# Two kinds of transformer block, each at depth two, 512 tokens

A Trainium2 kernel in Tile, and a series of changes to it. Each change is traced through the code, then its result is given.

The kernel emits four layers, two from `first()` (attention branches with gates) and two from `second()` (Fourier mixing, attention, convolution), over 512 tokens of width 1024. Most products run as `mm3`, three TensorE matmuls over hi and lo parts that `split` makes on ScalarE with VectorE or GpSimd. While the program is built, `Order` keeps a model clock: generators in `E.q` supply matmul steps, callbacks in `E.heap` issue the transposes and splits that must follow an evacuation, and `attend` interleaves scores, turns and values of the attention units. Tiles come from pools by tag: 20 slots of g4, 17 of g2, `NW` = 5 pairs of whi and wlo, and PSUM banks by `BANKS`. Tile adds the semaphores from the order in which the instructions are issued, so a read must be issued after the write that it needs.

## The inputs

The reference program's inputs, by name, type and shape:

~~~text
x: float32 [1, 512, 1024]
mem: float32 [1, 256, 1024]
positions: int32 [1, 512]
w_in: float32 [2, 1024, 2912]
rel_bias: float32 [2, 4, 257]
mla_q_norm: float32 [2, 192]
w_uq: float32 [2, 192, 384]
mla_kv_norm: float32 [2, 128]
w_ukv: float32 [2, 128, 512]
swa_sinks: float32 [2, 4]
w_mem_kv: float32 [2, 1024, 512]
w_out: float32 [2, 1024, 1024]
ln_gain: float32 [2, 1024]
ln_bias: float32 [2, 1024]
norm1_2: float32 [2, 1024]
w_in_2: float32 [2, 1024, 1280]
w_fourier_2: float32 [2, 512, 512]
b_fourier_2: float32 [2, 512]
q_norm_2: float32 [2, 64]
k_norm_2: float32 [2, 64]
sink_2: float32 [2, 8]
g_fourier_out_2: float32 [2, 512]
g_attn_out_2: float32 [2, 512]
w_o_2: float32 [2, 1024, 1024]
norm2_2: float32 [2, 1024]
w_up_2: float32 [2, 1024, 5632]
conv_w_2: float32 [2, 3, 5632]
conv_b_2: float32 [2, 5632]
w_down_2: float32 [2, 2816, 1024]
~~~

## The kernel

This version passes the check below. Parts that the changes do not touch are left out, as marked.

~~~python
import heapq
import math
from bisect import insort
from collections import deque
from contextlib import ExitStack
import numpy as np
import concourse.bass as bass
import concourse.tile as tile
from concourse import mybir
F32 = mybir.dt.float32
F32R = mybir.dt.float32r
I32 = mybir.dt.int32
AF = mybir.ActivationFunctionType
OP = mybir.AluOpType
AX = mybir.AxisListType
PSUM = bass.MemoryType.PSUM
D = 1024
S = 512
DEPTH = 2
MEM = 256
PROJ = 2912
FF = 2816
IN2 = 1280
BIG = 3.0e38
MAGIC = 12582912.0
ALPHA = (2.0 * DEPTH) ** 0.25
C_AQ, C_AK, C_AV, C_AG = 0, 256, 512, 768
C_B, C_BG = 1024, 1376
C_CQ, C_CKV, C_CG = 1632, 1888, 2144
C_MQ, C_MG = 2400, 2656
# ... lines 31 to 67 left out
BANKS = dict(g=3, s=2, t=2, o=1)
SEM, SLACK = 230, 700
ROPE_AT = 20000
WINDOW = 5
POOL_EACH = (0, 0, 0, 0)
class Engine:
# ... lines 74 to 82 left out
    def place(self, start, ns):
        self.busy = [b for b in self.busy if b[1] > self.order.now - 20000]
        start = max(start, self.order.now - 20000)
        for b in self.busy:
            if b[0] - start >= ns:
                break
            start = max(start, b[1])
        insort(self.busy, (start, start + ns))
        return start + ns
class Order:
    def __init__(self):
        self.now, self.dep, self.seq, self.heap, self.q = 0.0, 0.0, 0, [], deque()
        self.splits = [0] * 4
        self.banks = {tag: [0.0] * n for tag, n in BANKS.items()}
    def product(self, ns):
        self.now += ns
        self.dep = self.now + SEM
    def issued(self, engine, ns):
        self.dep = engine.place(self.dep, ns) + SEM
    def ahead(self, fn):
        dep, self.dep = self.dep, 0.0
        res = fn()
        self.dep = dep
        return res
    def emptied(self, tag):
        heapq.heapreplace(self.banks[tag], self.dep)
    def push(self, when, fn):
        self.seq += 1
        heapq.heappush(self.heap, (when, self.seq, fn))
    def at(self, delay, fn):
        self.push(self.now + delay, fn)
    def then(self, fn, tag=None):
        def ready():
            if tag and self.banks[tag][0] > self.now:
                self.push(self.banks[tag][0], ready)
            else:
                fn()
        self.push(self.dep + SLACK, ready)
    def due(self):
        while self.heap and self.heap[0][0] <= self.now:
            self.dep, _, fn = heapq.heappop(self.heap)
            fn()
    def add(self, *gens):
        self.q.extend(gens)
    def fill(self):
        while self.q:
            try:
                next(self.q[0])
                return True
            except StopIteration:
                self.q.popleft()
        return False
    def wait(self, until=None):
        if not self.fill():
            if self.heap:
                until = min(self.heap[0][0], until or self.heap[0][0])
            LOG.append((self.now, until - self.now))
            self.now = max(self.now, until)
    def settle(self):
        self.due()
        while self.heap:
            self.wait()
            self.due()
    def drain(self):
        while self.q:
            self.due()
            self.fill()
    def run(self, gen):
        for _ in gen:
            self.due()
    def attend(self, units):
        units, turns, values = deque(units), deque(), deque()
        while units or turns or values:
            self.due()
            times = []
            for queue, tag in ((values, None), (turns, "t"), (units, "s")):
                if not queue or queue is units and len(turns) + len(values) >= WINDOW:
                    continue
                when = max(0 if queue is units else queue[0][0], self.banks[tag][0] if tag else 0)
                if when > self.now:
                    times.append(when)
                    continue
                self.dep = self.now
                if queue is values:
                    queue.popleft()[1]()
                elif queue is turns:
                    _, turn, last = queue.popleft()
                    turn()
                    values.append((self.dep + SLACK, last))
                else:
                    scores, turn, last = queue.popleft()
                    scores()
                    turns.append((self.dep + SLACK, turn, last))
                break
            else:
                self.wait(min(times))
LOG = []
def two_blocks(tc, i, out):
    nc = tc.nc
    E = Order()
    PE, SP = nc.tensor, nc.sync
    ACT = Engine(nc.scalar, E, 50, 0.84)
    DVE = Engine(nc.vector, E, 60, 1.05, {"tensor_scalar": 0.53, "tensor_copy": 0.53, "tensor_tensor_reduce": 0.43})
    POOL = Engine(nc.gpsimd, E, 150, 2.1, {"memset": 1.0, "dma_start": 1.0})
    def dram(name, off, ap):
        t = i[name]
        return bass.AP(tensor=t.tensor, offset=t.offset + off, ap=ap)
    def f(ap):
        return ap.bitcast(F32)
    def cut(pair, fn):
        return fn(pair[0]), fn(pair[1])
    def mm(ps, a, b, start=True, stop=True):
        PE.matmul(ps, a, b, start=start, stop=stop)
        E.product(max(256, ps.shape[1]) / 2.37)
# ... lines 197 to 199 left out
    def mm3(ps, a, b, start=False, stop=False):
        mm(ps, a[0], b[0], start, False)
        mm(ps, a[0], b[1], False, False)
        mm(ps, a[1], b[0], False, stop)
    def pool_sub(dst, a, b):
        POOL.tensor_tensor(dst, a, b, OP.subtract)
    def split(dst, src, scale=None, pool=False):
        hi, lo = dst
        if scale is None:
            ACT.activation(hi, src, AF.Copy)
            if pool:
                pool_sub(lo, src, f(hi))
            else:
                DVE.tensor_tensor(lo, src, f(hi), OP.subtract)
        else:
            if isinstance(scale, float):
                ACT.activation(hi, src, AF.Copy, scale=scale)
            else:
                ACT.activation(hi, src, AF.Identity, scale=scale)
            DVE.scalar_tensor_tensor(lo, src, scale, f(hi), OP.mult, OP.subtract)
    with ExitStack() as top:
        cp = top.enter_context(tc.tile_pool(name="cp", bufs=1))
        xp = top.enter_context(tc.tile_pool(name="xp", bufs=1))
        wp = top.enter_context(tc.tile_pool(name="wp", bufs=1))
        sp = top.enter_context(tc.tile_pool(name="sp", bufs=40))
        pp = top.enter_context(tc.tile_pool(name="pp", bufs=1, space=PSUM))
        bp = top.enter_context(tc.tile_pool(name="bp", bufs=1))
        NW = 5
        def g4(shape, dt, name="g4"):
            return bp.tile(shape, dt, name=name, tag="g4", bufs=NB4)
        def g2(shape, dt, name="g2"):
            return bp.tile(shape, dt, name=name, tag="g2", bufs=NB2)
        def g4p(shape):
            return g4(shape, F32R, "g4h"), g4(shape, F32R, "g4l")
        def g2p(shape):
            return g2(shape, F32R, "g2h"), g2(shape, F32R, "g2l")
        def bank(tag="g"):
            return pp.tile([128, 512], F32, name="bank_" + tag, tag=tag, bufs=BANKS[tag])
        def small(n=4):
            return sp.tile([128, n], F32, name="small", tag="small")
        ident = cp.tile([128, 128], F32, name="ident")
        mhalf = cp.tile([128, 10], F32, name="mhalf")
        POOL.memset(mhalf, -0.5)
        POOL.dma_start(ident, dram("c1", 0, [[944, 128], [1, 128]]))
        def w_raw(pieces, shape):
            raw = wp.tile(shape, F32, name="raw", tag="raw", bufs=2)
            for dst, src in pieces(raw):
                SP.dma_start(dst, src)
            return raw
        def w_tiles(shape):
            return (wp.tile(shape, F32R, name="whi", tag="whi", bufs=NW),
                    wp.tile(shape, F32R, name="wlo", tag="wlo", bufs=NW))
        def w_split(view, shape, kind=0):
            w = w_tiles(shape)
            dst = w
            if len(view.shape) == 4:
                dst = cut(w, lambda a: a.rearrange("p k (a b) -> p k a b", b=view.shape[3]))
            each = POOL_EACH[kind]
            E.splits[kind] += 1
            E.ahead(lambda: split(dst, view, pool=each and E.splits[kind] % each == 0))
            return w
        def cols(name, base, stride, c0, n, k0=0, nk=8):
            return dram(name, base + k0 * 128 * stride + c0, [[stride, 128], [128 * stride, nk], [1, n]])
        def w_cols(name, base, stride, c0, n, k0, nk):
            return w_raw(lambda r: [(r, cols(name, base, stride, c0, n, k0, nk))], [128, nk, n])
        def stat_half(raw, j, kind=1):
            return w_split(raw[:, :, 128 * j:128 * j + 128], [128, 8, 128], kind)
        def nat_weights(name, base, stride, c0, n, nk=8):
            ks = min(nk, 2048 // n // 2 * 2)
            res = []
            for k0 in range(0, nk, ks):
                kn = min(ks, nk - k0)
                raw = w_cols(name, base, stride, c0, n, k0, kn)
                step = max(1, 1024 // n)
                for k1 in range(0, kn, step):
                    m = min(step, kn - k1)
                    w = w_split(raw[:, k1:k1 + m], [128, m, n])
                    res += [cut(w, lambda a, k=k: a[:, k]) for k in range(m)]
            return res
        def g_stat(w, xt, evac, n=512, tag="g"):
            ps = bank(tag)
            for kc in range(8):
                mm3(ps[:, :n], cut(w, lambda a: a[:, kc]), cut(xt(kc), lambda a: a), start=kc == 0, stop=kc == 7)
                yield
            evac(ps)
        def g_nat(ws, xt, n, evac, blocks=range(4)):
            for t in blocks:
                ps = bank()
                for k, w in enumerate(ws):
                    mm3(ps[:, :n], xt(k, t), w, start=k == 0, stop=k == len(ws) - 1)
                    yield
                evac(t, ps[:, :n])
        def rsqrt(dst, src):
            POOL.tensor_tensor(dst, src, mhalf[:, :dst.shape[1]], OP.pow)
        XT = {}
        X = [None] * 4
        dp = top.enter_context(tc.tile_pool(name="dp", bufs=1, space=bass.MemoryType.DRAM))
        def rows(ap, t):
            return bass.AP(tensor=ap.tensor, offset=ap.offset + t * 128 * D, ap=[[D, 128], [1, D]])
        def store_x(t):
            if t == 0:
                XT["d"] = dp.tile([S, D], F32, name="xd", tag="xd", bufs=2)
            SP.dma_start(XT["d"][128 * t:128 * t + 128], X[t])
        def load_x(src=None):
            for t in range(4):
                X[t] = g4([128, D], F32, "x")
                SP.dma_start(X[t], XT["d"][128 * t:128 * t + 128] if src is None else rows(src, t))
        def xt_tiles():
            return tuple(xp.tile([128, 8, S], F32R, name="xt" + n, tag="xt" + n) for n in "hl")
        def new_xt():
            XT["x"] = xt_tiles()
        def xk(kc):
            return cut(XT["x"], lambda a: a[:, kc])
        def xkt(kc, t):
            return cut(XT["x"], lambda a: a[:, kc, 128 * t:128 * t + 128])
        def to_xt(t, src):
# ... lines 316 to 327 left out
        def softmax(p, n, mn, src=None, sink=0):
# ... lines 329 to 331 left out
            DVE.tensor_scalar(p[:, :n], p[:, :n], sm, None, OP.mult)
        def v_tile(blocks, heads):
            return g4([128, blocks, heads, 128], F32R, "v")
        def v_out(v, src, scale=None):
# ... lines 336 to 351 left out
        def first():
# ... lines 353 to 355 left out
            pos_i = bp.tile([128, 4], I32, name="pos_i")
# ... lines 357 to 406 left out
            def rotate(dst, src, cos, sin, nh, d):
# ... lines 408 to 414 left out
                dst(a, b)
            def silu_gate(dst, ps):
                th = g2([128, 512], F32, "th")
                ACT.activation(th, ps, AF.Tanh, scale=0.5)
                DVE.scalar_tensor_tensor(dst, th, 1.0, ps, OP.add, OP.mult)
            def head_out(yt, p, r, o, sg, ys):
                if r == 0:
                    ys[p] = g2([128, 512], F32, "y")
                y = ys[p]
                join(y, o, r, 0.5)
                if r == 1:
# ... lines 426 to 428 left out
                    pool_sub(lo, y, f(hi))
            def causal_units(get_q, get_k, get_v, get_mask, sg, yt):
                units, ys = [], {}
                for p in range(2):
# ... lines 433 to 448 left out
                                def turn():
                                    pr = st["p"]
                                    if k == 0:
                                        pts[half] = g2p([128, 2, 256]) if half == 0 else g4p([128, 4, 256])
                                    split(cut(pts[half], lambda a: a[:, 0:b + 1, 128 * k:128 * k + 128]),
                                          turn_p(pr, n))
                                    E.emptied("t")
# ... lines 456 to 470 left out
                return units
            def mem_units(q, km, vm, sg, yt):
                units, ys = [], {}
                for p in range(2):
# ... lines 475 to 493 left out
                                def turn():
                                    pr = st["p"]
                                    pt = st["pt"] = g2p([128, 2, 256])
                                    tp = bank("t")
                                    for j in range(4):
                                        turn128(tp[:, 128 * j:128 * j + 128], pr[:, 128 * j:128 * j + 128], ident)
                                    split(cut(pt, lambda a: a.rearrange("p j (b q) -> p b j q", b=2)),
                                          tp.rearrange("p (b j q) -> p b j q", b=2, j=2))
                                    E.emptied("t")
# ... lines 503 to 514 left out
            def g_mem_kv(l, res):
# ... lines 516 to 526 left out
                for p in range(2):
                    yield from g_stat(stat_half(rawk, p), lambda kc: cut(mt[kc // 4], lambda a: a[:, kc % 4]),
                                      lambda ps: split(cut(km, lambda a: a[:, p]), ps[:, :256]), n=256)
                vm = v_tile(2, 4)
                ws = nat_weights("w_mem_kv", base, 512, 256, 256)
                yield from g_nat(ws, lambda k, b: cut(mt[k // 4], lambda a: a[:, k % 4, 128 * b:128 * b + 128]), 256,
                                 lambda b, ps: v_out(vm[:, b], ps.rearrange("p (h e) -> p h e", h=4)),
                                 range(2))
                res["km"], res["vm"] = km, vm
            def g_proj(l, c0, evac, pairs=False):
                raw = w_cols("w_in", l * D * PROJ, PROJ, c0, 256, 0, 8)
                v = raw.rearrange("p k (s t e) -> p k t s e", s=2, t=2)
                for p in range(2):
                    w = w_split(v[:, :, p], [128, 8, 128], 1) if pairs else stat_half(raw, p)
                    yield from g_stat(w, xk, lambda ps: evac(p, ps))
            def g_gates(l, c0, res, key, pairs=False):
                sg = res[key] = g4([128, 2, S], F32, "sg")
                yield from g_proj(l, c0, lambda p, ps: silu_gate(sg[:, p], ps), pairs)
            def g_qk(l, c0, scale, res, key):
                q = res[key] = g4p([128, 2, S])
                yield from g_proj(l, c0, lambda p, ps: split(cut(q, lambda a: a[:, p]), ps, scale))
            def g_proj_nat(l, c0, n, evac):
                ws = nat_weights("w_in", l * D * PROJ, PROJ, c0, n)
                yield from g_nat(ws, xkt, n, evac)
            def g_av(l, res):
                va = res["va"] = [v_tile(2, 4) for _ in range(2)]
                yield from g_proj_nat(l, C_AV, 256, lambda t, ps: v_out(
                    va[t // 2][:, t % 2], ps.rearrange("p (h e) -> p h e", h=4)))
            def bias_tile(l, h):
                tt = g2([128, 512], F32, "toep")
                SP.dma_start(tt, dram("rel", (l * 4 + h) * 640 + 1, [[1, 128], [1, 512]]))
                t = g2([128, 512], F32, "nb")
                POOL.tensor_tensor(t, mask_a, tt[:, ::-1], OP.subtract)
                return t
            def out_weights(l, groups):
                ws = []
                for yt, rows in groups:
                    def pieces(r):
                        return [(r[p0:p0 + n], dram("w_out", l * D * D + r0 * D, [[D, n], [kstep * D, 2], [1, D]]))
                                for p0, n, r0, kstep in rows]
                    raw = w_raw(pieces, [128, 2, D])
                    for k in range(2):
                        ws.append((cut(yt, lambda a: a[:, k]), w_split(raw[:, k], [128, D])))
                return ws
            def g_out(ws, t, is_first):
                for h in range(2):
                    ps = bank()
                    for k, (y, w) in enumerate(ws):
                        mm3(ps, cut(y, lambda a: a[:, 128 * t:128 * t + 128]),
                            cut(w, lambda a: a[:, 512 * h:512 * h + 512]), start=k == 0, stop=k == len(ws) - 1)
                        yield
                    xs = X[t][:, 512 * h:512 * h + 512]
                    if is_first:
                        DVE.scalar_tensor_tensor(xs, xs, ALPHA, ps, OP.mult, OP.add)
                    else:
                        DVE.tensor_tensor(xs, xs, ps, OP.add)
            def g_b(l, res):
                gb = g2([128, 320], F32, "gb")
                bcast(gb[:, 0:192], "mla_q_norm", l * 192, 192)
                bcast(gb[:, 192:320], "mla_kv_norm", l * 128, 128)
                ct = res["ct"] = g4p([128, 2, S])
                kvt = res["kvt"] = g2p([128, S])
                kr = res["kr"] = bp.tile([128, 4, 32], F32, name="kr", tag="kr", bufs=1)
                rst = res["rst"] = bp.tile([128, 4, 2], F32, name="rst", tag="rst", bufs=1)
                def evac(t, ps):
                    nat = g2([128, 384], F32, "nat")
                    DVE.tensor_tensor(nat[:, 0:320], ps[:, 0:320], gb, OP.mult)
                    junk = g2([128, 192], F32, "junk")
                    ss = small(2)
                    ACT.activation(junk, ps[:, 0:192], AF.Square, scale=192.0 ** -0.5, accum_out=ss[:, 0:1])
                    ACT.activation(junk[:, 0:128], ps[:, 192:320], AF.Square, scale=128.0 ** -0.5,
                                   accum_out=ss[:, 1:2])
                    DVE.tensor_scalar(ss, ss, 1e-6, None, OP.add)
                    rsqrt(rst[:, t], ss)
                    DVE.tensor_scalar(rst[:, t, 0:1], rst[:, t, 0:1], -(96.0 ** -0.5), None, OP.mult)
                    ACT.activation(nat[:, 320:352], ps[:, 320:352], AF.Copy)
                    rotate(lambda a, b: POOL.tensor_tensor(kr[:, t:t + 1], a, b, OP.add), nat[:, None, 320:352],
                           rope[:, t, 128:160], rope[:, t, 160:192], 1, 32)
                    def late():
                        tp = bank("t")
                        turn128(tp[:, 0:128], nat[:, 0:128], ident)
                        turn128(tp[0:64, 128:256], nat[:, 128:192], ident)
                        turn128(tp[:, 256:384], nat[:, 192:320], ident)
                        q = slice(128 * t, 128 * t + 128)
                        split(cut(ct, lambda a: a[:, 0, q]), tp[:, 0:128])
                        split(cut(ct, lambda a: a[0:64, 1, q]), tp[0:64, 128:256])
                        split(cut(kvt, lambda a: a[:, q]), tp[:, 256:384])
                        E.emptied("t")
                    E.then(late, "t")
                yield from g_proj_nat(l, C_B, 352, evac)
            def g_c(l, res):
                qc = res["qc"] = g4p([128, 2, S])
                kc = res["kc"] = g2p([128, S])
                vc = res["vc"] = v_tile(4, 2)
                def cq_evac(t, ps):
                    nat = g2([128, 4, 64], F32, "natc")
                    ACT.activation(nat.rearrange("p h e -> p (h e)"), ps, AF.Copy, scale=-0.125)
                    ro = g2([128, 2, 2, 64], F32, "ro")
                    rotate(lambda a, b: POOL.tensor_tensor(ro.rearrange("p t s e -> p s t e"),
                                                           a.rearrange("p (s t) e -> p s t e", s=2),
                                                           b.rearrange("p (s t) e -> p s t e", s=2), OP.add),
                           nat, rope[:, t, 0:64], rope[:, t, 64:128], 4, 64)
                    def late():
                        tp = bank("t")
                        for k in range(2):
                            turn128(tp[:, 128 * k:128 * k + 128], ro[:, k].rearrange("p s e -> p (s e)"), ident)
                        split(cut(qc, lambda a: a[:, :, 128 * t:128 * t + 128]),
                              tp[:, 0:256].rearrange("p (k n) -> p k n", k=2))
                        E.emptied("t")
                    E.then(late, "t")
                def ckv_evac(t, ps):
                    nat = g2([128, 2, 64], F32, "natk")
                    ACT.activation(nat.rearrange("p h e -> p (h e)"), ps[:, 0:128], AF.Copy)
                    v_out(vc[:, t], ps[:, 128:256].rearrange("p (h e) -> p h e", h=2))
                    ro = g2([128, 2, 64], F32, "ro")
                    rotate(lambda a, b: POOL.tensor_tensor(ro, a, b, OP.add), nat, rope[:, t, 0:64],
                           rope[:, t, 64:128], 2, 64)
                    def late():
                        tp = bank("t")
                        turn128(tp[:, 0:128], ro.rearrange("p h e -> p (h e)"), ident)
                        split(cut(kc, lambda a: a[:, 128 * t:128 * t + 128]), tp[:, 0:128])
                        E.emptied("t")
                    E.then(late, "t")
                yield from g_proj_nat(l, C_CQ, 256, cq_evac)
                yield from g_proj_nat(l, C_CKV, 256, ckv_evac)
            def sink_units(l, res, yt):
                qc, kc, vc = res["qc"], res["kc"], res["vc"]
                sk, nsk = small(), small()
                bcast(sk, "swa_sinks", l * 4, 4)
                DVE.tensor_scalar(nsk, sk, -1.0, None, OP.mult)
                units, ys = [], {}
                for p in range(2):
                    for r in range(2):
                        pts = {}
                        for b in range(4):
                            def one(p=p, r=r, b=b, pts=pts):
                                h = 2 * r + p
                                n = 128 if b == 0 else 256
                                k0 = 128 * (b + 1) - n
                                st = {}
                                def scores():
                                    s = bank("s")
                                    mm3(s[:, :n], cut(qc, lambda a: a[64 * r:64 * r + 64, p, 128 * b:128 * b + 128]),
                                        cut(kc, lambda a: a[64 * r:64 * r + 64, k0:k0 + n]), start=True, stop=True)
                                    pr = st["p"] = g2([128, 260], F32, "p")
                                    mn = small(1)
                                    POOL.tensor_copy(pr[:, n:n + 1], nsk[:, h:h + 1])
                                    E.product(0)
                                    DVE.tensor_tensor_reduce(pr[:, :n], s[:, :n], mask_c[:, 256 - n:], 1.0,
                                                             nsk[:, h:h + 1], OP.add, OP.min, mn)
                                    E.emptied("s")
                                    softmax(pr, n, mn, sink=1)
                                def turn():
                                    pr = st["p"]
                                    if b == 0:
                                        pts[0] = g4p([128, 8, 128])
                                    j0 = 0 if b == 0 else 2 * b - 1
                                    split(cut(pts[0], lambda a: a[:, j0:2 * b + 1]), turn_p(pr, n))
                                    E.emptied("t")
                                def values():
                                    if b != 3:
                                        return
                                    o = bank("o")
                                    for j in (0, 2, 1, 3):
                                        m = 128 if j == 3 else 256
                                        mm_values(o[:, 128 * j:128 * j + m], vc[:, j, r],
                                                  cut(pts[0], lambda a: a[:, 2 * j:2 * j + m // 128].rearrange(
                                                      "p j q -> p (j q)")), j == 0, j == 3)
                                    head_out(yt, p, r, o, res["sgc"], ys)
                                return scores, turn, values
                            units.append(one())
                return units
            def g_up(l, res):
                ct, kvt, kr, rst = res["ct"], res["kvt"], res["kr"], res["rst"]
                raw = w_raw(lambda r: [(r[:, 0], dram("w_uq", l * 192 * 384, [[384, 128], [1, 384]])),
                                       (r[0:64, 1], dram("w_uq", (l * 192 + 128) * 384, [[384, 64], [1, 384]]))],
                            [128, 2, 384])
                wuq = w_tiles([128, 2, 384])
                split(cut(wuq, lambda a: a[:, 0]), raw[:, 0])
                split(cut(wuq, lambda a: a[0:64, 1]), raw[0:64, 1])
                raw = w_raw(lambda r: [(r, dram("w_ukv", l * 128 * 512, [[512, 128], [1, 512]]))], [128, 512])
                wukv = w_split(raw, [128, 512])
                vb = res["vb"] = [v_tile(2, 4) for _ in range(2)]
                qk = res["qk"] = xt_tiles()
                def late(src, n, q):
                    tp = bank("t")
                    for h in range(4):
                        turn128(tp[0:96, 128 * h:128 * h + 128], src[:, h], ident)
                    split(cut(qk, lambda a: a[0:96, n:n + 4, q]), tp[0:96].rearrange("p (h n) -> p h n", h=4))
                    E.emptied("t")
                for t in range(4):
                    q = slice(128 * t, 128 * t + 128)
                    ps = bank()
                    mm3(ps[:, 0:384], cut(ct, lambda a: a[:, 0, q]), cut(wuq, lambda a: a[:, 0]), start=True)
                    mm3(ps[:, 0:384], cut(ct, lambda a: a[0:64, 1, q]), cut(wuq, lambda a: a[0:64, 1]), stop=True)
                    nq = g2([128, 4, 96], F32, "nq")
                    ACT.activation(nq.rearrange("p h e -> p (h e)"), ps[:, 0:384], AF.Identity, scale=rst[:, t, 0:1])
                    rotate(lambda a, b: POOL.tensor_tensor(nq[:, :, 64:96], a, b, OP.add), nq[:, :, 64:96],
                           rope[:, t, 128:160], rope[:, t, 160:192], 4, 32)
                    E.then(lambda src=nq, q=q: late(src, 0, q), "t")
                    yield
                    ps = bank()
                    mm3(ps, cut(kvt, lambda a: a[:, q]), wukv, start=True, stop=True)
                    nk = g2([128, 4, 96], F32, "nk")
                    pv = ps.rearrange("p (h e) -> p h e", h=4)
                    ACT.activation(nk[:, :, 0:64], pv[:, :, 0:64], AF.Identity, scale=rst[:, t, 1:2])
                    POOL.tensor_copy(nk[:, :, 64:96], kr[:, t:t + 1].to_broadcast([128, 4, 32]))
                    E.then(lambda src=nk, q=q: late(src, 4, q), "t")
                    v_out(vb[t // 2][:, t % 2], pv[:, :, 64:128], rst[:, t, 1:2])
                    yield
            def layer1(l, res, boundary, nxt, gains):
# ... lines 738 to 744 left out
                ytm = g4p([128, 2, S])
                E.add(g_gates(l, C_MG, res, "sgm"), g_qk(l, C_AQ, -0.125, res, "qa"),
                      g_qk(l, C_AK, 1.0, res, "ka"), g_av(l, res))
                for _ in range(8):
# ... lines 749 to 751 left out
                yta = g4p([128, 2, S])
                def rows64(a, h):
                    return a[64 * (h % 2):64 * (h % 2) + 64, h // 2]
                qa, ka, va = res["qa"], res["ka"], res["va"]
                E.add(g_gates(l, C_AG, res, "sga"), g_c(l, res))
                E.attend(causal_units(lambda h, b: cut(qa, lambda a: rows64(a, h)[:, 128 * b:128 * b + 128]),
                                      lambda h, n: cut(ka, lambda a: rows64(a, h)[:, :n]),
                                      lambda j: va[j // 2], bias, lambda: res["sga"], yta))
                E.drain()
                E.add(g_gates(l, C_CG, res, "sgc", True), g_b(l, res), g_gates(l, C_BG, res, "sgb"), g_up(l, res))
                E.settle()
                ytc = g4p([128, 2, S])
                E.attend(sink_units(l, res, ytc))
                E.drain()
                gains()
                ytb = g4p([128, 2, S])
                load_x(i["x"] if l == 0 else None)
                ws = out_weights(l, [(ytm, [(0, 128, 768, 128)]), (yta, [(0, 128, 0, 128)])])
                E.add(*[g_out(ws, t, True) for t in range(4)])
                E.settle()
                qk, vb = res["qk"], res["vb"]
                E.attend(causal_units(lambda h, b: cut(qk, lambda a: a[0:96, h, 128 * b:128 * b + 128]),
                                      lambda h, n: cut(qk, lambda a: a[0:96, 4 + h, :n]),
                                      lambda j: vb[j // 2], lambda h, b: mask_a, lambda: res["sgb"], ytb))
                E.drain()
                ws = out_weights(l, [(ytc, [(0, 64, 512, 64), (64, 64, 640, 64)]), (ytb, [(0, 128, 256, 128)])])
                g = bcast(g4([128, D], F32, "lng"), "ln_gain", l * D, D)
                bb = bcast(g4([128, D], F32, "lnb"), "ln_bias", l * D, D)
                new_xt()
                def norm(t):
                    st6 = sp.tile([128, 2, 6], F32, name="st6", tag="st6", bufs=4)
# ... lines 783 to 820 left out
            def between():
                E.add(g_mem_kv(1, res2))
            def go(t):
                store_x(t)
                E.then(lambda: to_xt(t, X[t]), "t")
# ... lines 826 to 828 left out
        def rms_to_xt(t, gain):
            ss, junk = small(1), g4([128, D], F32, "h")
            ACT.activation(junk, X[t], AF.Square, scale=D ** -0.5, accum_out=ss)
            DVE.tensor_scalar(ss, ss, 1e-6, None, OP.add)
            rsqrt(ss, ss)
            DVE.scalar_tensor_tensor(junk, X[t], ss, gain, OP.mult, OP.mult)
            return lambda: to_xt(t, junk)
        def second():
            ones = cp.tile([128, 1], F32, name="ones")
# ... lines 838 to 895 left out
            def rope_gains(l, res):
                if l == 0:
                    c2 = const["c2"] = g4([128, 896], F32, "c2")
                    POOL.dma_start(c2, dram("c2", 0, [[896, 128], [1, 896]]))
                rope = const["c2"][:, 384:896].rearrange("p (t c) -> p t c", t=4)
                g = g2([128, 4, 64], F32, "hg")
                bcast(g[:, 0], "q_norm_2", l * 64, 64)
                bcast(g[:, 2], "k_norm_2", l * 64, 64)
                DVE.tensor_scalar(g[:, 0], g[:, 0], -0.125, None, OP.mult)
                for c in (0, 2):
                    DVE.tensor_copy(g[:, c + 1].rearrange("p (s e) -> p s e", s=2),
                                    g[:, c].rearrange("p (s e) -> p s e", s=2)[:, ::-1])
                tab = res["tab"] = g4([128, 4, 4, 64], F32, "tab")
                for c in range(4):
                    POOL.tensor_tensor(tab[:, c], rope[:, :, 64 * (c % 2):64 * (c % 2) + 64],
                                       g[:, c, None, :].to_broadcast([128, 4, 64]), OP.mult)
            def g_u(l, res):
                ws = nat_weights("w_in_2", l * D * IN2, IN2, 0, 512)
                u = res["u"] = [g4p([128, 2, S]) for _ in range(2)]
                yield from g_nat(ws, xkt, 512, lambda t, ps: split(cut(u[t // 2], lambda a: a[:, t % 2]), ps))
            def dft_pair(k):
                raw = w_raw(lambda r: [(r, dram("dft", k * 256 * S, [[S, 128], [128 * S, 2], [1, S]]))], [128, 2, S])
                return w_split(raw, [128, 2, S], 3)
            def g_fourier(l, res):
                u = res["u"]
                ft = [dft_pair(k) for k in range(2)]
                big = res["big"] = xt_tiles()
                ab = cut(big, lambda a: a[:, 0:4])
                yf = res["yf"] = cut(big, lambda a: a[:, 4:8])
                def table(c):
                    return cut(ft[c // 2], lambda a: a[:, c % 2])
                for s in range(4):
                    ps = bank()
                    for c in range(4):
                        mm3(ps, cut(u[c // 2], lambda a: a[:, c % 2, 128 * s:128 * s + 128]), table(c),
                            start=c == 0, stop=c == 3)
                        yield
                    split(cut(ab, lambda a: a[:, s]), ps, 1.0 / 512)
                p, q, ny = g4p([128, 2, 258]), g2p([128, 2, 256]), g2p([1, 258])
                for dst, c0, n, m0, m in [(cut(p, lambda a, b=b: a[:, b]), 128 * b, 128, 0, 258) for b in range(2)] + \
                        [(cut(q, lambda a, b=b: a[:, b]), 256 + 128 * b, 128, 256, 256) for b in range(2)] + \
                        [(ny, 256, 1, 0, 258)]:
# ... lines 938 to 957 left out
                gf = small()
                POOL.dma_start(gf, dram("g_fourier_out_2", l * 512, [[1, 128], [128, 4]]))
                sqs = res["sqf"] = g2([128, 512], F32, "sqf")
                for c in range(4):
                    cs = slice(128 * c, 128 * c + 128)
                    pv = bank()
                    for b in range(2):
                        mm3(pv[:, 0:256], cut(wmi, lambda a: a[:, b, cs]), cut(q, lambda a: a[:, b]),
                            start=b == 0, stop=b == 1)
                        yield
                    vs = g2([128, 256], F32, "vs")
                    ACT.activation(vs, pv[:, 0:256], AF.Copy)
                    pu = bank()
                    for b in range(2):
                        mm3(pu[:, 0:258], cut(wpl, lambda a: a[:, b, cs]), cut(p, lambda a: a[:, b]), start=b == 0)
                        yield
                    mm3(pu[:, 0:258], cut(wny, lambda a: a[:, cs]), ny, stop=True)
                    yield
                    y = g2([128, 512], F32, "yf")
                    b1 = bf[:, c:c + 1]
                    DVE.scalar_tensor_tensor(y[:, 1:256], pu[:, 1:256], b1, vs[:, 1:256], OP.add, OP.subtract)
                    DVE.scalar_tensor_tensor(y[:, 511:256:-1], pu[:, 1:256], b1, vs[:, 1:256], OP.add, OP.add)
                    DVE.tensor_scalar(y[:, 0:257:256], pu[:, 0:257:256], b1, None, OP.add)
                    split(cut(yf, lambda a: a[:, c]), y, gf[:, c:c + 1])
                    squares(sqs, c, y)
            def squares(acc, c, y):
                if c == 0:
                    ACT.activation(acc, y, AF.Square)
                else:
                    sq = g2([128, 512], F32, "sq")
                    ACT.activation(sq, y, AF.Square)
                    POOL.tensor_tensor(acc, acc, sq, OP.add)
            def token_rstd(acc):
                ps = bank()
                for t in range(4):
                    PE.matmul(ps[:, t:t + 1], acc[:, 128 * t:128 * t + 128], ones, start=True, stop=True)
                r = small()
                DVE.tensor_scalar(r, ps[:, 0:4], 1.0 / 512, 1e-6, OP.mult, OP.add)
# ... lines 996 to 1034 left out
                                def turn():
                                    pr = st["p"]
                                    if b == 0:
                                        pts[0] = g4p([128, 8, 128])
                                        pts[1] = g2p([128, 2, 128])
                                    tp = turn_p(pr, n)
                                    if b < 2:
                                        split(cut(pts[0], lambda a: a[:, b:3 * b + 3:2]), tp)
                                    else:
                                        m = 4 - b
                                        split(cut(pts[0], lambda a: a[:, 3 * b - 2:3 * b - 1 + 2 * m - 2:2]), tp[:, 0:m])
                                        split(cut(pts[1], lambda a: a[:, b - 2:b - 1]), tp[:, m:m + 1])
                                    E.emptied("t")
# ... lines 1048 to 1093 left out
            def conv_weights(l):
                cw = bp.tile([128, 4, 44], F32, name="cw", tag="cw", bufs=1)
# ... lines 1096 to 1159 left out
            def layer2(l, res, nxt, gains):
# ... lines 1161 to 1174 left out
                def outs():
                    rstd = []
                    for t in range(4):
                        yield from g_wo(ws, lambda k: cut(res["ya"][k // 2], lambda a: a[:, k % 2]), rstd, t,
                                        lambda: rstd.append(token_rstd(res["sqa"])))
                        turn = rms_to_xt(t, g)
                        def late(t=t, turn=turn):
                            turn()
                            if t % 2:
                                E.add(first_tiles(t // 2))
# ... lines 1185 to 1192 left out
        def next_input(l, st):
            def go(t):
                ps = bank()
                for k, w in enumerate(st["w"]):
                    mm3(ps, xkt(k, t), w, start=k == 0, stop=k == 7)
                    yield
                q_evac(l, st, t, ps)
            def nxt(t):
                if t == 0:
                    st["g"] = bcast(g4([128, D], F32, "g1n"), "norm1_2", l * D, D)
                    if l:
                        new_xt()
                    st["w"] = nat_weights("w_in_2", l * D * IN2, IN2, 512, 512)
                store_x(t)
                turn = rms_to_xt(t, st["g"])
                def late():
                    turn()
                    E.add(go(t))
                E.then(late, "t")
            return nxt
        layer1, res2 = first()
        layer2, rope_gains, q_evac = second()
        st = [{}, {}]
        layer1(1, res2, lambda: None, next_input(0, st[0]), lambda: rope_gains(0, st[0]))
        layer2(0, st[0], next_input(1, st[1]), lambda: rope_gains(1, st[1]))
        E.settle()
        E.drain()
        layer2(1, st[1], lambda t: SP.dma_start(rows(out, t), X[t]), lambda: None)
NB4, NB2 = 20, 17
_NAMES = ['x', 'mem', 'positions', 'w_in', 'mla_q_norm', 'w_uq', 'mla_kv_norm', 'w_ukv', 'swa_sinks', 'w_mem_kv',
# ... lines 1223 to 1236 left out
def kernel(**inputs):
# ... lines 1238 to 1241 left out
    aps = {n: nc.dram_tensor(n, a.shape, mybir.dt.from_np(a.dtype), kind="ExternalInput").ap()
           for n, a in arrays.items()}
    out = nc.dram_tensor("out_0_dram", (1, S, D), F32, kind="ExternalOutput").ap()
# ... lines 1245 to 1249 left out
~~~

## The check

Each version is built for the chip and then run in the instruction-level simulator with its race detector on. The run must end, and the outputs must be finite and agree with the reference within bounds. A version can fail by a data race (a PSUM bank conflict among them), a semaphore race, a deadlock, NaN or inf, wrong values, a read of memory that it has not written, or a refusal by the build. The simulator fills memory that was never written with NaN and refuses most reads of bytes that still belong to an earlier tile. Tile gives a tile its slot at its first write; tiles of one tag take their slots in the order in which the code first writes them, while other ready work may be reordered; a deadlock over slots is found when the kernel is built.

## Change 1, to the kernel above

This one passes the check and is taken as given; a later change starts from it.

~~~diff
--- before.py
+++ after.py
@@ -136,7 +136,6 @@
         if not self.fill():
             if self.heap:
                 until = min(self.heap[0][0], until or self.heap[0][0])
-            LOG.append((self.now, until - self.now))
             self.now = max(self.now, until)
     def settle(self):
         self.due()
@@ -176,7 +175,6 @@
                 break
             else:
                 self.wait(min(times))
-LOG = []
 def two_blocks(tc, i, out):
     nc = tc.nc
     E = Order()
@@ -282,7 +280,7 @@
                 mm3(ps[:, :n], cut(w, lambda a: a[:, kc]), cut(xt(kc), lambda a: a), start=kc == 0, stop=kc == 7)
                 yield
             evac(ps)
-        def g_nat(ws, xt, n, evac, blocks=range(4)):
+        def g_nat(ws, xt, n, evac, blocks=range(4), meanwhile=None):
             for t in blocks:
                 ps = bank()
                 for k, w in enumerate(ws):
~~~

## Change 2, on top of change 1

~~~diff
--- before.py
+++ after.py
@@ -93,6 +93,7 @@
     def __init__(self):
         self.now, self.dep, self.seq, self.heap, self.q = 0.0, 0.0, 0, [], deque()
         self.splits = [0] * 4
+        self.open = {}
         self.banks = {tag: [0.0] * n for tag, n in BANKS.items()}
     def product(self, ns):
         self.now += ns
@@ -111,13 +112,20 @@
         heapq.heappush(self.heap, (when, self.seq, fn))
     def at(self, delay, fn):
         self.push(self.now + delay, fn)
-    def then(self, fn, tag=None):
+    def then(self, fn, tag=None, group=None):
         def ready():
             if tag and self.banks[tag][0] > self.now:
                 self.push(self.banks[tag][0], ready)
             else:
                 fn()
+                self.open[group] -= 1
+        self.open[group] = self.open.get(group, 0) + 1
         self.push(self.dep + SLACK, ready)
+    def until(self, group):
+        self.due()
+        while self.open.get(group):
+            self.wait()
+            self.due()
     def due(self):
         while self.heap and self.heap[0][0] <= self.now:
             self.dep, _, fn = heapq.heappop(self.heap)
@@ -136,6 +144,7 @@
         if not self.fill():
             if self.heap:
                 until = min(self.heap[0][0], until or self.heap[0][0])
+            LOG.append((self.now, until - self.now))
             self.now = max(self.now, until)
     def settle(self):
         self.due()
@@ -175,6 +184,7 @@
                 break
             else:
                 self.wait(min(times))
+LOG = []
 def two_blocks(tc, i, out):
     nc = tc.nc
     E = Order()
@@ -284,6 +294,8 @@
             for t in blocks:
                 ps = bank()
                 for k, w in enumerate(ws):
+                    if meanwhile and (t, k) in meanwhile:
+                        meanwhile[t, k]()
                     mm3(ps[:, :n], xt(k, t), w, start=k == 0, stop=k == len(ws) - 1)
                     yield
                 evac(t, ps[:, :n])
@@ -631,7 +643,7 @@
                         split(cut(qc, lambda a: a[:, :, 128 * t:128 * t + 128]),
                               tp[:, 0:256].rearrange("p (k n) -> p k n", k=2))
                         E.emptied("t")
-                    E.then(late, "t")
+                    E.then(late, "t", "c")
                 def ckv_evac(t, ps):
                     nat = g2([128, 2, 64], F32, "natk")
                     ACT.activation(nat.rearrange("p h e -> p (h e)"), ps[:, 0:128], AF.Copy)
@@ -644,7 +656,7 @@
                         turn128(tp[:, 0:128], ro.rearrange("p h e -> p (h e)"), ident)
                         split(cut(kc, lambda a: a[:, 128 * t:128 * t + 128]), tp[:, 0:128])
                         E.emptied("t")
-                    E.then(late, "t")
+                    E.then(late, "t", "c")
                 yield from g_proj_nat(l, C_CQ, 256, cq_evac)
                 yield from g_proj_nat(l, C_CKV, 256, ckv_evac)
             def sink_units(l, res, yt):
@@ -756,8 +768,8 @@
                                       lambda h, n: cut(ka, lambda a: rows64(a, h)[:, :n]),
                                       lambda j: va[j // 2], bias, lambda: res["sga"], yta))
                 E.drain()
-                E.add(g_gates(l, C_CG, res, "sgc", True), g_b(l, res), g_gates(l, C_BG, res, "sgb"), g_up(l, res))
-                E.settle()
+                E.add(g_gates(l, C_CG, res, "sgc", True), g_b(l, res), g_up(l, res))
+                E.until("c")
                 ytc = g4p([128, 2, S])
                 E.attend(sink_units(l, res, ytc))
                 E.drain()
@@ -765,7 +777,7 @@
                 ytb = g4p([128, 2, S])
                 load_x(i["x"] if l == 0 else None)
                 ws = out_weights(l, [(ytm, [(0, 128, 768, 128)]), (yta, [(0, 128, 0, 128)])])
-                E.add(*[g_out(ws, t, True) for t in range(4)])
+                E.add(g_gates(l, C_BG, res, "sgb"), *[g_out(ws, t, True) for t in range(4)])
                 E.settle()
                 qk, vb = res["qk"], res["vb"]
                 E.attend(causal_units(lambda h, b: cut(qk, lambda a: a[0:96, h, 128 * b:128 * b + 128]),
@@ -907,16 +919,18 @@
                 for c in range(4):
                     POOL.tensor_tensor(tab[:, c], rope[:, :, 64 * (c % 2):64 * (c % 2) + 64],
                                        g[:, c, None, :].to_broadcast([128, 4, 64]), OP.mult)
+            def dft_pair(k):
+                raw = w_raw(lambda r: [(r, dram("dft", k * 256 * S, [[S, 128], [128 * S, 2], [1, S]]))], [128, 2, S])
+                return w_split(raw, [128, 2, S], 3)
             def g_u(l, res):
                 ws = nat_weights("w_in_2", l * D * IN2, IN2, 0, 512)
                 u = res["u"] = [g4p([128, 2, S]) for _ in range(2)]
-                yield from g_nat(ws, xkt, 512, lambda t, ps: split(cut(u[t // 2], lambda a: a[:, t % 2]), ps))
-            def dft_pair(k):
-                raw = w_raw(lambda r: [(r, dram("dft", k * 256 * S, [[S, 128], [128 * S, 2], [1, S]]))], [128, 2, S])
-                return w_split(raw, [128, 2, S], 3)
+                ft = res["ft"] = []
+                yield from g_nat(ws, xkt, 512, lambda t, ps: split(cut(u[t // 2], lambda a: a[:, t % 2]), ps),
+                                 meanwhile={(2, 0): lambda: ft.append(dft_pair(0)), (3, 3): lambda: ft.append(dft_pair(1))})
             def g_fourier(l, res):
                 u = res["u"]
-                ft = [dft_pair(k) for k in range(2)]
+                ft = res["ft"]
                 big = res["big"] = xt_tiles()
                 ab = cut(big, lambda a: a[:, 0:4])
                 yf = res["yf"] = cut(big, lambda a: a[:, 4:8])
@@ -1205,7 +1219,7 @@
                 turn = rms_to_xt(t, st["g"])
                 def late():
                     turn()
-                    E.add(go(t))
+                    E.then(lambda: E.add(go(t)))
                 E.then(late, "t")
             return nxt
         layer1, res2 = first()
~~~

The change waits only for group "c" before sink_units, moves the sgb gates behind the sink attention, issues the dft_pair splits inside g_u, and queues go(t) through E.then. Two things are to be checked: whether g_b's late callbacks write each block of ct and kvt before g_up issues its reads of it, and whether ft and g_u's weights obtain whi and wlo slots within NW.

`E.until("c")` counts only g_c's callbacks, and `E.drain()` empties the queue, not the heap. The `fill` that ends g_b runs `evac` for t = 3, which pushes `late` without a group, and goes straight on to g_up's first step. g_up reads block 3 of ct in its seventh step, after 3 × (6 × 162 + 3 × 216) ns = 4.86 µs of products.

That `late` waits for eight printed engine calls in series, nine `SEM` and `SLACK`: 4.1 µs at the `Engine` rates, before the multiplications inside `rotate`. g_up's own callbacks for t = 0 have shorter chains. With the two multiplications inside `rotate`, 217 ns and a `SEM` each, `late` is due 5.0 µs after that `evac` at the earliest, and later where one of its calls finds its engine booked. So `late` likely misses that step, and the seventh step's `mm3` reads ct's hi tile, a g4h, where block 3 still holds the slot's earlier tile.

The weights do fit: g_u makes four pairs, `dft_pair(0)` takes the fifth, and `dft_pair(1)` at (3, 3) reuses the pair of k = 0, 1, read for the last time at (3, 1).

Verdict: it reads memory that it has not written, or goes out of bounds.

Result: the version read memory that it had not written, or went out of bounds.

~~~text
RuntimeError: Attempt to read data for sbuf tensor g4h_1967 (id: 320) accessed memory that's potentially conflicting with
  - g4l_1834 (line 237, 
~~~

## Change 3, to the kernel above

This one passes the check and is taken as given; a later change starts from it.

~~~diff
--- before.py
+++ after.py
@@ -93,6 +93,8 @@
     def __init__(self):
         self.now, self.dep, self.seq, self.heap, self.q = 0.0, 0.0, 0, [], deque()
         self.splits = [0] * 4
+        self.open = {}
+        self.norms = 0
         self.banks = {tag: [0.0] * n for tag, n in BANKS.items()}
     def product(self, ns):
         self.now += ns
@@ -111,13 +113,25 @@
         heapq.heappush(self.heap, (when, self.seq, fn))
     def at(self, delay, fn):
         self.push(self.now + delay, fn)
-    def then(self, fn, tag=None):
+    def then(self, fn, tag=None, group=None):
         def ready():
             if tag and self.banks[tag][0] > self.now:
                 self.push(self.banks[tag][0], ready)
             else:
                 fn()
+                self.open[group] -= 1
+        self.open[group] = self.open.get(group, 0) + 1
         self.push(self.dep + SLACK, ready)
+    def force(self, group):
+        while self.open.get(group):
+            when, _, fn = heapq.heappop(self.heap)
+            self.now = max(self.now, when)
+            fn()
+    def until(self, group):
+        self.due()
+        while self.open.get(group):
+            self.wait()
+            self.due()
     def due(self):
         while self.heap and self.heap[0][0] <= self.now:
             self.dep, _, fn = heapq.heappop(self.heap)
~~~

## Change 4, on top of change 3

~~~diff
--- before.py
+++ after.py
@@ -94,7 +94,6 @@
         self.now, self.dep, self.seq, self.heap, self.q = 0.0, 0.0, 0, [], deque()
         self.splits = [0] * 4
         self.open = {}
-        self.norms = 0
         self.banks = {tag: [0.0] * n for tag, n in BANKS.items()}
     def product(self, ns):
         self.now += ns
@@ -296,10 +295,12 @@
                 mm3(ps[:, :n], cut(w, lambda a: a[:, kc]), cut(xt(kc), lambda a: a), start=kc == 0, stop=kc == 7)
                 yield
             evac(ps)
-        def g_nat(ws, xt, n, evac, blocks=range(4)):
+        def g_nat(ws, xt, n, evac, blocks=range(4), meanwhile=None):
             for t in blocks:
                 ps = bank()
                 for k, w in enumerate(ws):
+                    if meanwhile and (t, k) in meanwhile:
+                        meanwhile[t, k]()
                     mm3(ps[:, :n], xt(k, t), w, start=k == 0, stop=k == len(ws) - 1)
                     yield
                 evac(t, ps[:, :n])
@@ -556,6 +557,11 @@
             def g_gates(l, c0, res, key, pairs=False):
                 sg = res[key] = g4([128, 2, S], F32, "sg")
                 yield from g_proj(l, c0, lambda p, ps: silu_gate(sg[:, p], ps), pairs)
+            def g_half_gates(l, c0, res, key, p):
+                if p == 0:
+                    res[key] = g4([128, 2, S], F32, "sg")
+                raw = w_cols("w_in", l * D * PROJ, PROJ, c0 + 128 * p, 128, 0, 8)
+                yield from g_stat(stat_half(raw, 0), xk, lambda ps: silu_gate(res[key][:, p], ps))
             def g_qk(l, c0, scale, res, key):
                 q = res[key] = g4p([128, 2, S])
                 yield from g_proj(l, c0, lambda p, ps: split(cut(q, lambda a: a[:, p]), ps, scale))
@@ -626,7 +632,7 @@
                         split(cut(ct, lambda a: a[0:64, 1, q]), tp[0:64, 128:256])
                         split(cut(kvt, lambda a: a[:, q]), tp[:, 256:384])
                         E.emptied("t")
-                    E.then(late, "t")
+                    E.then(late, "t", "b")
                 yield from g_proj_nat(l, C_B, 352, evac)
             def g_c(l, res):
                 qc = res["qc"] = g4p([128, 2, S])
@@ -647,7 +653,7 @@
                         split(cut(qc, lambda a: a[:, :, 128 * t:128 * t + 128]),
                               tp[:, 0:256].rearrange("p (k n) -> p k n", k=2))
                         E.emptied("t")
-                    E.then(late, "t")
+                    E.then(late, "t", "c")
                 def ckv_evac(t, ps):
                     nat = g2([128, 2, 64], F32, "natk")
                     ACT.activation(nat.rearrange("p h e -> p (h e)"), ps[:, 0:128], AF.Copy)
@@ -660,7 +666,7 @@
                         turn128(tp[:, 0:128], ro.rearrange("p h e -> p (h e)"), ident)
                         split(cut(kc, lambda a: a[:, 128 * t:128 * t + 128]), tp[:, 0:128])
                         E.emptied("t")
-                    E.then(late, "t")
+                    E.then(late, "t", "c")
                 yield from g_proj_nat(l, C_CQ, 256, cq_evac)
                 yield from g_proj_nat(l, C_CKV, 256, ckv_evac)
             def sink_units(l, res, yt):
@@ -711,6 +717,7 @@
                             units.append(one())
                 return units
             def g_up(l, res):
+                E.force("b")
                 ct, kvt, kr, rst = res["ct"], res["kvt"], res["kr"], res["rst"]
                 raw = w_raw(lambda r: [(r[:, 0], dram("w_uq", l * 192 * 384, [[384, 128], [1, 384]])),
                                        (r[0:64, 1], dram("w_uq", (l * 192 + 128) * 384, [[384, 64], [1, 384]]))],
@@ -772,8 +779,9 @@
                                       lambda h, n: cut(ka, lambda a: rows64(a, h)[:, :n]),
                                       lambda j: va[j // 2], bias, lambda: res["sga"], yta))
                 E.drain()
-                E.add(g_gates(l, C_CG, res, "sgc", True), g_b(l, res), g_gates(l, C_BG, res, "sgb"), g_up(l, res))
-                E.settle()
+                E.add(g_gates(l, C_CG, res, "sgc", True), g_b(l, res), g_half_gates(l, C_BG, res, "sgb", 0),
+                      g_up(l, res))
+                E.until("c")
                 ytc = g4p([128, 2, S])
                 E.attend(sink_units(l, res, ytc))
                 E.drain()
@@ -781,7 +789,7 @@
                 ytb = g4p([128, 2, S])
                 load_x(i["x"] if l == 0 else None)
                 ws = out_weights(l, [(ytm, [(0, 128, 768, 128)]), (yta, [(0, 128, 0, 128)])])
-                E.add(*[g_out(ws, t, True) for t in range(4)])
+                E.add(g_gates(l, C_BG, res, "sgb"), *[g_out(ws, t, True) for t in range(4)])
                 E.settle()
                 qk, vb = res["qk"], res["vb"]
                 E.attend(causal_units(lambda h, b: cut(qk, lambda a: a[0:96, h, 128 * b:128 * b + 128]),
@@ -923,16 +931,18 @@
                 for c in range(4):
                     POOL.tensor_tensor(tab[:, c], rope[:, :, 64 * (c % 2):64 * (c % 2) + 64],
                                        g[:, c, None, :].to_broadcast([128, 4, 64]), OP.mult)
+            def dft_pair(k):
+                raw = w_raw(lambda r: [(r, dram("dft", k * 256 * S, [[S, 128], [128 * S, 2], [1, S]]))], [128, 2, S])
+                return w_split(raw, [128, 2, S], 3)
             def g_u(l, res):
                 ws = nat_weights("w_in_2", l * D * IN2, IN2, 0, 512)
                 u = res["u"] = [g4p([128, 2, S]) for _ in range(2)]
-                yield from g_nat(ws, xkt, 512, lambda t, ps: split(cut(u[t // 2], lambda a: a[:, t % 2]), ps))
-            def dft_pair(k):
-                raw = w_raw(lambda r: [(r, dram("dft", k * 256 * S, [[S, 128], [128 * S, 2], [1, S]]))], [128, 2, S])
-                return w_split(raw, [128, 2, S], 3)
+                ft = res["ft"] = []
+                yield from g_nat(ws, xkt, 512, lambda t, ps: split(cut(u[t // 2], lambda a: a[:, t % 2]), ps),
+                                 meanwhile={(2, 0): lambda: ft.append(dft_pair(0)), (3, 3): lambda: ft.append(dft_pair(1))})
             def g_fourier(l, res):
                 u = res["u"]
-                ft = [dft_pair(k) for k in range(2)]
+                ft = res["ft"]
                 big = res["big"] = xt_tiles()
                 ab = cut(big, lambda a: a[:, 0:4])
                 yf = res["yf"] = cut(big, lambda a: a[:, 4:8])
@@ -1221,7 +1231,7 @@
                 turn = rms_to_xt(t, st["g"])
                 def late():
                     turn()
-                    E.add(go(t))
+                    E.then(lambda: E.add(go(t)))
                 E.then(late, "t")
             return nxt
         layer1, res2 = first()
~~~

The change groups the late callbacks, forces "b" in g_up, waits only for "c" before sink_units, adds g_half_gates, moves the full sgb gates later, and prefetches ft in g_u. Two things are to be checked: whether the tile that res["sgb"] names when head_out reads it has both halves written, and whether ft and g_u's weights obtain whi and wlo slots within NW.

`g_half_gates(..., 0)` binds `res["sgb"]` to a tile and writes one half. After `E.drain()` a full `g_gates` is first in the queue. g_up's last callback is then still in the heap, so `E.settle()` must fill: the first step binds `res["sgb"]` to a new tile, and `causal_units` gets `lambda: res["sgb"]`. That callback lies at least 2.1 µs ahead, four steps of 648 ns or more. In `attend` every pass with nothing ready gives `g_gates` a step; two s banks and a window of five force such passes from the third unit on, so half 0, at most about five advances on, is written before p = 0 ends and half 1, eight more on, before p = 1 ends.

For n = 512, `nat_weights` makes four pairs of two k each. `dft_pair(0)` is the fifth of `NW` = 5. `dft_pair(1)`, at (3, 3), follows the matmuls (3, 0) and (3, 1), the last readers of the first pair, whose slot it takes.

The dropped settle is covered too: `E.drain()` has registered all eight g_c callbacks before `E.until("c")`, and `E.force("b")` runs whichever of g_b's four are still in the heap before g_up's first matmul.

Verdict: it passes the check.

Result: the version passed the check.

## Change 5, on top of change 4

~~~diff
--- before.py
+++ after.py
@@ -717,7 +717,6 @@
                             units.append(one())
                 return units
             def g_up(l, res):
-                E.force("b")
                 ct, kvt, kr, rst = res["ct"], res["kvt"], res["kr"], res["rst"]
                 raw = w_raw(lambda r: [(r[:, 0], dram("w_uq", l * 192 * 384, [[384, 128], [1, 384]])),
                                        (r[0:64, 1], dram("w_uq", (l * 192 + 128) * 384, [[384, 64], [1, 384]]))],
@@ -789,7 +788,7 @@
                 ytb = g4p([128, 2, S])
                 load_x(i["x"] if l == 0 else None)
                 ws = out_weights(l, [(ytm, [(0, 128, 768, 128)]), (yta, [(0, 128, 0, 128)])])
-                E.add(g_gates(l, C_BG, res, "sgb"), *[g_out(ws, t, True) for t in range(4)])
+                E.add(g_half_gates(l, C_BG, res, "sgb", 1), *[g_out(ws, t, True) for t in range(4)])
                 E.settle()
                 qk, vb = res["qk"], res["vb"]
                 E.attend(causal_units(lambda h, b: cut(qk, lambda a: a[0:96, h, 128 * b:128 * b + 128]),
~~~

The change removes E.force("b") from the start of g_up and computes only the second half of sgb after the sink attention, in place of both halves. Two things are to be checked: whether both halves of the tile in res["sgb"] are written before head_out reads them, and whether g_b's late callbacks write each block of ct and kvt before g_up issues its reads of it.

`g_half_gates(..., 0)` creates the tile in `res["sgb"]` and writes `[:, 0]`; it stands before g_up in the queue, so `E.drain()` finishes it. The call with p = 1 does not rebind the key and writes `[:, 1]` of the same tile. It needs nine advances and is first in the queue: `E.settle()` has g_up's last callback at least 2.1 µs ahead and gives four steps of 648 ns or more. The rest fall in the idle passes of `attend`, which two s banks force from the third unit on, while half 1 is read only after all units of p = 0.

Let T be the time of g_b's last `evac`. Eight gate steps of 3 × 216 ns take 5.18 µs, and g_up reaches block 3 after 4.86 µs more, at T + 10.0 µs. That block's `late` is due after 4.1 µs of printed calls, `SEM` and `SLACK`, plus `rotate` on 32 columns. `due` runs before every turn and every fill, so it takes a free t bank first, and g_up's own callbacks are due only later. Earlier blocks are registered 3.56 µs apart and have longer gaps, about 12 µs and up.

Verdict: it passes the check.

Result: the version passed the check.

## Change 6, to the kernel above

~~~diff
--- before.py
+++ after.py
@@ -282,10 +282,12 @@
                 mm3(ps[:, :n], cut(w, lambda a: a[:, kc]), cut(xt(kc), lambda a: a), start=kc == 0, stop=kc == 7)
                 yield
             evac(ps)
-        def g_nat(ws, xt, n, evac, blocks=range(4)):
+        def g_nat(ws, xt, n, evac, blocks=range(4), meanwhile=None):
             for t in blocks:
                 ps = bank()
                 for k, w in enumerate(ws):
+                    if meanwhile and (t, k) in meanwhile:
+                        meanwhile[t, k]()
                     mm3(ps[:, :n], xt(k, t), w, start=k == 0, stop=k == len(ws) - 1)
                     yield
                 evac(t, ps[:, :n])
@@ -758,8 +760,7 @@
                                       lambda h, n: cut(ka, lambda a: rows64(a, h)[:, :n]),
                                       lambda j: va[j // 2], bias, lambda: res["sga"], yta))
                 E.drain()
-                E.add(g_gates(l, C_CG, res, "sgc", True), g_b(l, res), g_gates(l, C_BG, res, "sgb"), g_up(l, res))
-                E.settle()
+                E.add(g_gates(l, C_CG, res, "sgc", True), g_b(l, res), g_up(l, res))
                 ytc = g4p([128, 2, S])
                 E.attend(sink_units(l, res, ytc))
                 E.drain()
@@ -767,7 +768,7 @@
                 ytb = g4p([128, 2, S])
                 load_x(i["x"] if l == 0 else None)
                 ws = out_weights(l, [(ytm, [(0, 128, 768, 128)]), (yta, [(0, 128, 0, 128)])])
-                E.add(*[g_out(ws, t, True) for t in range(4)])
+                E.add(g_gates(l, C_BG, res, "sgb"), *[g_out(ws, t, True) for t in range(4)])
                 E.settle()
                 qk, vb = res["qk"], res["vb"]
                 E.attend(causal_units(lambda h, b: cut(qk, lambda a: a[0:96, h, 128 * b:128 * b + 128]),
@@ -909,16 +910,18 @@
                 for c in range(4):
                     POOL.tensor_tensor(tab[:, c], rope[:, :, 64 * (c % 2):64 * (c % 2) + 64],
                                        g[:, c, None, :].to_broadcast([128, 4, 64]), OP.mult)
+            def dft_pair(k):
+                raw = w_raw(lambda r: [(r, dram("dft", k * 256 * S, [[S, 128], [128 * S, 2], [1, S]]))], [128, 2, S])
+                return w_split(raw, [128, 2, S], 3)
             def g_u(l, res):
                 ws = nat_weights("w_in_2", l * D * IN2, IN2, 0, 512)
                 u = res["u"] = [g4p([128, 2, S]) for _ in range(2)]
-                yield from g_nat(ws, xkt, 512, lambda t, ps: split(cut(u[t // 2], lambda a: a[:, t % 2]), ps))
-            def dft_pair(k):
-                raw = w_raw(lambda r: [(r, dram("dft", k * 256 * S, [[S, 128], [128 * S, 2], [1, S]]))], [128, 2, S])
-                return w_split(raw, [128, 2, S], 3)
+                ft = res["ft"] = []
+                yield from g_nat(ws, xkt, 512, lambda t, ps: split(cut(u[t // 2], lambda a: a[:, t % 2]), ps),
+                                 meanwhile={(2, 0): lambda: ft.append(dft_pair(0)), (3, 3): lambda: ft.append(dft_pair(1))})
             def g_fourier(l, res):
                 u = res["u"]
-                ft = [dft_pair(k) for k in range(2)]
+                ft = res["ft"]
                 big = res["big"] = xt_tiles()
                 ab = cut(big, lambda a: a[:, 0:4])
                 yf = res["yf"] = cut(big, lambda a: a[:, 4:8])
@@ -1207,7 +1210,7 @@
                 turn = rms_to_xt(t, st["g"])
                 def late():
                     turn()
-                    E.add(go(t))
+                    E.then(lambda: E.add(go(t)))
                 E.then(late, "t")
             return nxt
         layer1, res2 = first()
~~~

The change drops E.settle() before the sink attention, moves the sgb gates behind it, issues the dft_pair splits inside g_u, and queues go(t) through E.then. Two things are to be checked: whether g_c's late callbacks write qc and kc before the scores of sink_units read them, and whether g_b's late callbacks write ct and kvt before g_up reads them.

`E.drain()` ends with g_c's last `ckv_evac`, at model time D, which pushes `late` for block 3 of kc. It is due no sooner than D + 1.97 µs: `SEM`, a 128-column ScalarE copy, the GpSimd add, a `SEM` after each, and `SLACK`, with v_out and the rest of `rotate` on top. `attend` now follows at once, and nothing in it waits for that callback.

Units b = 0 and b = 1 issue their scores at D and D + 324 ns. Both s banks are then held, so one sgc step of 648 ns is filled in; b = 2 starts at about D + 1.3 µs and b = 3 at about D + 1.6 µs. There `k0` is 256, and `mm3` reads `kc[:, 256:512]`, the g2h tile of kc, whose block 3 still holds the slot's earlier tile. The blocks of qc were registered over 10 µs before D and are written.

g_up now follows g_b directly, so its reads of ct and kvt have lost the gate steps that kept them behind g_b's callbacks, a second fault. It lies behind 16 sgc steps and 32 g_b steps, so the read of kc is met first.

Verdict: it reads memory that it has not written, or goes out of bounds.

Result: the version read memory that it had not written, or went out of bounds.

~~~text
RuntimeError: Attempt to read data for sbuf tensor g2h_1364 (id: 225) accessed memory that's potentially conflicting with
  - g2h_792 (line 231, 
~~~

## Change 7, to the kernel above

~~~diff
--- before.py
+++ after.py
@@ -970,14 +970,16 @@
                     pu = bank()
                     for b in range(2):
                         mm3(pu[:, 0:258], cut(wpl, lambda a: a[:, b, cs]), cut(p, lambda a: a[:, b]), start=b == 0)
-                        yield
+                    yield
                     mm3(pu[:, 0:258], cut(wny, lambda a: a[:, cs]), ny, stop=True)
                     yield
                     y = g2([128, 512], F32, "yf")
                     b1 = bf[:, c:c + 1]
-                    DVE.scalar_tensor_tensor(y[:, 1:256], pu[:, 1:256], b1, vs[:, 1:256], OP.add, OP.subtract)
-                    DVE.scalar_tensor_tensor(y[:, 511:256:-1], pu[:, 1:256], b1, vs[:, 1:256], OP.add, OP.add)
-                    DVE.tensor_scalar(y[:, 0:257:256], pu[:, 0:257:256], b1, None, OP.add)
+                    for lo, c0, n in ((1, 0, 128), (2, 129, 127)):
+                        a, b = pu[:, c0:c0 + n], vs[:, c0:c0 + n]
+                        DVE.scalar_tensor_tensor(y[:, lo:256:2], a, b1, b, OP.add, OP.subtract)
+                        DVE.scalar_tensor_tensor(y[:, 512 - lo:256:-2], a, b1, b, OP.add, OP.add)
+                    DVE.tensor_scalar(y[:, 0:257:256], pu[:, 128:257:128], b1, None, OP.add)
                     split(cut(yf, lambda a: a[:, c]), y, gf[:, c:c + 1])
                     squares(sqs, c, y)
             def squares(acc, c, y):
@@ -1207,7 +1209,7 @@
                 turn = rms_to_xt(t, st["g"])
                 def late():
                     turn()
-                    E.add(go(t))
+                    E.then(lambda: E.add(go(t)))
                 E.then(late, "t")
             return nxt
         layer1, res2 = first()
~~~

The change reads pu and vs in g_fourier as odd and even column groups when filling y, drops one yield per c, and queues go(t) through E.then. Two things are to be checked: whether the columns of pu and vs stand in the order that the new slices assume, and whether every go(t) is queued and run before layer2 needs its results.

In the kernel above, `y[:, 1:256]` takes `pu[:, 1:256]`, `y[:, 511:256:-1]` takes the same columns mirrored, and `y[:, 0:257:256]` takes columns 0 and 256. Column m of pu and of vs therefore belongs to output m. The diff leaves the dft table, `p`, `q`, `wmi`, `wpl` and the matmuls into `pu` and `pv` alone, so the columns stay in that order.

The new slices take columns 0 to 127 for outputs 1, 3, ..., 255, and 129 to 255 for 2, 4, ..., 254. Output 1 gets column 0, output 3 column 1, output 2 column 129, output 0 column 128. 2i + 1 = i and 2 + 2i = 129 + i have no solution in range, so of 512 columns only y[256] is right. All slices have matching lengths and stay inside written columns, so nothing is refused; `split` and `squares` pass the permuted y on.

`E.add(go(t))` already came from a heap callback. Now a second one adds it, with t bound by `nxt(t)`; `settle` loops while the heap holds anything, and `E.drain()` then empties the queue before `layer2(1, ...)`. The column order makes the output wrong.

Verdict: it gives wrong values.

Result: the version gave wrong values.

~~~text
output 0 (1, 512, 1024): relative error 1.257e+00 (under 2e-2 is asked for); farthest at (0, 239, 235): -17.629343032836914 for 77.47832489013672
~~~

## Change 8, on top of change 4

~~~diff
--- before.py
+++ after.py
@@ -632,7 +632,7 @@
                         split(cut(ct, lambda a: a[0:64, 1, q]), tp[0:64, 128:256])
                         split(cut(kvt, lambda a: a[:, q]), tp[:, 256:384])
                         E.emptied("t")
-                    E.then(late, "t", "b")
+                    E.then(late, "t")
                 yield from g_proj_nat(l, C_B, 352, evac)
             def g_c(l, res):
                 qc = res["qc"] = g4p([128, 2, S])
@@ -789,7 +789,7 @@
                 ytb = g4p([128, 2, S])
                 load_x(i["x"] if l == 0 else None)
                 ws = out_weights(l, [(ytm, [(0, 128, 768, 128)]), (yta, [(0, 128, 0, 128)])])
-                E.add(g_gates(l, C_BG, res, "sgb"), *[g_out(ws, t, True) for t in range(4)])
+                E.add(g_half_gates(l, C_BG, res, "sgb", 1), *[g_out(ws, t, True) for t in range(4)])
                 E.settle()
                 qk, vb = res["qk"], res["vb"]
                 E.attend(causal_units(lambda h, b: cut(qk, lambda a: a[0:96, h, 128 * b:128 * b + 128]),
~~~

The change registers g_b's late callbacks without the group "b" and computes only the second half of sgb after the sink attention, in place of both halves. Two things are to be checked: whether g_b's late callbacks write each block of ct and kvt before g_up issues its reads of it, and whether both halves of res["sgb"] are written before head_out reads them.

`E.then(late, "t")` now counts under `None`, so `self.open.get("b")` finds no key and `E.force("b")` returns at once. What stands between g_b and g_up is the half gate: eight steps of 3 × 216 ns, 5.18 µs after g_b's last `evac`. g_up adds 4.86 µs before it reads block 3, 10.0 µs in all. The callback for that block is due after 4.1 µs of printed engine calls, `SEM` and `SLACK`, plus `rotate` on 32 columns. If both t banks are held, `ready` returns at the time that the first of them is emptied, and `due` runs ahead of each turn in `attend` and each fill in `drain`. g_up's own callbacks are registered after 5.18 µs and come due later. Blocks 0 to 2 are registered 3.56 µs apart and have about 12 µs or more.

The p = 0 call creates the sgb tile and writes `[:, 0]` before g_up; `E.drain()` completes it. The p = 1 call writes `[:, 1]` of the same tile. It is first in the queue, gets four steps or more in `E.settle()`, and the rest in passes of `attend` that wait for s banks and `SLACK` during p = 0, before the units of p = 1 end.

Verdict: it passes the check.

Result: the version passed the check.
